# A change to a kernel

A Trainium2 kernel in Tile for eight cores. Each change is traced through the code before it is run; then its result is given, and at the end why.

## The inputs

From the reference program:

~~~python
D_MODEL = 1024
BATCH = 1
SEQ = 512
DEPTH = 1
HEAD_DIM = 64
A_HEADS = 8
A_KV = 2
A_GROUP = A_HEADS // A_KV
A_WINDOW = 128
B_HEADS = 8
B_KV = 2
B_GROUP = B_HEADS // B_KV
CMP_LEN = 32
CMP_STRIDE = 16
CMP_HIDDEN = 256
SLC_LEN = 64
SLC_TOPK = 16
B_WINDOW = 512
Q_BLOCK = 128
REL_BUCKETS = 32
REL_MAX_EXACT = 16
REL_MAX_DIST = 128
PEER_HEADS = 8
PEER_KEYS = 128
PEER_EXPERTS = PEER_KEYS * PEER_KEYS
PEER_QDIM = 256
PEER_HALF = PEER_QDIM // 2
PEER_TOPK = 16
PEER_CHUNK = 128
PLE_DIM = 256
EPS = 1e-6
A_QW = A_HEADS * HEAD_DIM
A_KVW = A_KV * HEAD_DIM
B_QW = B_HEADS * HEAD_DIM
B_KVW = B_KV * HEAD_DIM
IN_SPLIT_SIZES = (A_QW, A_KVW, A_KVW, B_QW, B_KVW, B_KVW, B_KVW, B_KVW, B_KVW, B_KVW, 3 * B_HEADS, 2 * D_MODEL)
IN_COLS = sum(IN_SPLIT_SIZES)
kernel_name = "hybrid_swa_nsa_peer_block"
_drawn_inputs = setup_float32
def setup_float32(seed: int = 0) -> dict:
    key = jax.random.key(0)
    ks = jax.random.split(key, 32)
    f32 = jnp.float32
    def nrm(k, shape, scale):
        return jax.random.normal(k, shape, f32) * scale
    L, D = DEPTH, D_MODEL
    return {
        'x': nrm(ks[0], (BATCH, SEQ, D), 1.0),
        'p': nrm(ks[1], (DEPTH, BATCH, SEQ, PLE_DIM), 1.0),
        'g_mix': 1.0 + nrm(ks[2], (L, D), 0.05),
        'w_in': nrm(ks[3], (L, D, IN_COLS), D ** -0.5),
        'a_sink': nrm(ks[4], (L, A_KV, A_GROUP), 0.5),
        'rel_bias': nrm(ks[5], (REL_BUCKETS, A_HEADS + B_HEADS), 0.5),
        'cmp_pos': nrm(ks[6], (L, CMP_LEN, HEAD_DIM), 0.1),
        'cmp_k_w1': nrm(ks[7], (L, CMP_LEN * HEAD_DIM, CMP_HIDDEN), (CMP_LEN * HEAD_DIM) ** -0.5),
        'cmp_k_w2': nrm(ks[8], (L, CMP_HIDDEN, HEAD_DIM), CMP_HIDDEN ** -0.5),
        'cmp_v_w1': nrm(ks[9], (L, CMP_LEN * HEAD_DIM, CMP_HIDDEN), (CMP_LEN * HEAD_DIM) ** -0.5),
        'cmp_v_w2': nrm(ks[10], (L, CMP_HIDDEN, HEAD_DIM), CMP_HIDDEN ** -0.5),
        'w_up_a': nrm(ks[11], (L, A_QW, D), A_QW ** -0.5),
        'w_up_b': nrm(ks[12], (L, B_QW, D), B_QW ** -0.5),
        'w_o': nrm(ks[13], (L, D, D), D ** -0.5),
        'g_ffn': 1.0 + nrm(ks[14], (L, D), 0.05),
        'peer_wq': nrm(ks[15], (L, D, PEER_HEADS * PEER_QDIM), D ** -0.5),
        'peer_k1': nrm(ks[16], (L, PEER_KEYS, PEER_HALF), PEER_HALF ** -0.5),
        'peer_k2': nrm(ks[17], (L, PEER_KEYS, PEER_HALF), PEER_HALF ** -0.5),
        'peer_u': nrm(ks[18], (L, PEER_EXPERTS, D), D ** -0.5),
        'peer_v': nrm(ks[19], (L, PEER_EXPERTS, D), 0.5),
        'g_ple': 1.0 + nrm(ks[20], (L, D), 0.05),
        'w_ple_gate': nrm(ks[21], (L, D, D), D ** -0.5),
        'w_ple': nrm(ks[22], (L, PLE_DIM, D), PLE_DIM ** -0.5),
        'g_final': 1.0 + nrm(ks[23], (D,), 0.05),
    }
def setup_float32(seed=0):
    import zlib
    import numpy as np
    out = dict(_drawn_inputs(seed))
    spreads = {}
    factors = {'a_sink': 6.374, 'g_ple': 6.548}
    for name, (base, spread) in spreads.items():
        noise = np.random.default_rng([zlib.crc32(name.encode()), seed]).standard_normal(out[name].shape)
        drawn = base * np.exp(spread * noise) if base else spread * noise
        out[name] = __import__('jax').numpy.asarray(drawn.astype(out[name].dtype))
    for name, factor in factors.items():
        out[name] = (out[name] * factor).astype(out[name].dtype)
    return out
def setup_inputs():
    return {k: jnp.asarray(v).astype(jnp.bfloat16) for k, v in setup_float32(0).items()}
~~~

## The kernel

This version passes the check below. Parts that the changes do not touch are left out, as marked.

~~~python
import numpy as np
import ml_dtypes
import concourse.bass as bass
import concourse.tile as tile
from concourse import mybir
from concourse.kernels.custom_comms.mesh import tile_mesh_einops_device
F32 = mybir.dt.float32
BF = mybir.dt.bfloat16
FH = mybir.dt.float16
I32 = mybir.dt.int32
ACT = mybir.ActivationFunctionType
ALU = mybir.AluOpType
# ... lines 13 to 44 left out
def kernel(tc, ins, outs):
    nc = tc.nc
    out = outs[0]
    pid = nc.partition_id()
    grp = nc.snap(pid // 4, min_val=0, max_val=1)
    x = ins["x"][0]
    w_in = ins["w_in"][0]
    def kp(ap, p=128):
        return ap.rearrange("(c p) n -> p c n", p=p)
    E = mybir.EngineType
    SYNC = mybir.DependencyInfo(mybir.DependencyClass.Sync, mybir.DependencyReason.DATA)
    with (
        tc.sbuf_pool(name="big", bufs=1) as big,
        tc.sbuf_pool(name="con", bufs=1) as con,
        tc.sbuf_pool(name="wk", bufs=2) as wk,
        tc.psum_pool(name="ps", bufs=1) as ps,
        tc.manual_schedule(engines={E.PE, E.Activation, E.DVE, E.SP}),
    ):
        def mm_tile(shape, name):
            return ps.tile(shape, F32, name=name, tag="mm", bufs=3)
        def tp_tile(shape, name, dt=BF):
            return ps.tile(shape, dt, name=name, tag="tp", bufs=3)
        def sm_tile(shape, name):
            return ps.tile(shape, F32, name=name, tag="sm", bufs=2)
        def after(ins, dep):
            tc.add_manual_dep(ins.ins, dep.ins.name, SYNC, reason="keep the DMA queue short")
        bulk = []
        def ld(out_, in_, gate=None, depth=None):
            ins = nc.sync.dma_start(out=out_, in_=in_)
            if depth is not None and len(bulk) >= depth:
                after(ins, bulk[-depth])
            if gate is not None:
                after(ins, gate)
            bulk.append(ins)
            return ins
        rel = con.tile([32, 16], BF, name="rel")
        sel_d = nc.inline_tensor(_bias_select(), name="bias_select")
        sel = con.tile([33, 2, 384], BF, name="sel", tag="c_g")
        grow = con.tile([32, 128], BF, name="grow")
# ... lines 84 to 92 stand in the diff
        wcol(0, pid * 64, 64)
        wcol(64, pid * 64 + 768, 64)
        wcol(128, grp * 64 + 512, 64)
        wcol(192, grp * 64 + 1536, 64)
        wcol(256, grp * 64 + 1280, 64)
# ... lines 98 to 102 left out
        ld(wz[:, :, 640:664], kp(w_in[:, 2048:2072]))
        w1 = big.tile([128, 2, 16, 256], BF, name="w1", tag="t16a")
        for j, nm in enumerate(("cmp_k_w1", "cmp_v_w1")):
            for c in range(4):
                ld(w1[:, j, 4 * c:4 * c + 4], kp(ins[nm][0][c * 512:(c + 1) * 512]), depth=4)
        w2 = con.tile([128, 2, 2, 64], BF, name="w2")
        ld(w2[:, 0], kp(ins["cmp_k_w2"][0]))
        ld(w2[:, 1], kp(ins["cmp_v_w2"][0]))
        u_d = ins["peer_u"][0]
        uT = big.tile([128, 16, 8, 128], BF, name="uT")
        us = {}
        def load_u(e, gate=None):
            us[e] = wk.tile([128, 1024], BF, name=f"us{e}", tag="us", bufs=8)[:]
            ld(us[e], u_d[e * 128:(e + 1) * 128, :], depth=3, gate=gate)
        def tr_u(e, eng):
            ups = tp_tile([128, 8, 128], f"ups{e}")
            for c in range(8):
                nc.tensor.transpose(ups[:, c, :], us[e][:, c * 128:(c + 1) * 128], ident[:])
            if eng == "a":
# ... lines 122 to 137 stand in the diff
        wqh = [big.tile([128, 8, 1024], BF, name="wq0", tag="t16e")]
# ... lines 139 to 164 stand in the diff
                                fill=NEG, base=-31, channel_multiplier=1)
        nc.gpsimd.memset(cmask[:, :, 31:32], -1.0e29)
        iota_i = con.tile([128, 128], I32, name="iota_i")
        nc.gpsimd.iota(iota_i[:], pattern=[[1, 128]], base=0, channel_multiplier=0)
        for j, nm in ((1, "g_ffn"), (2, "g_ple")):
            nc.gpsimd.dma_start(out=grow[8 * j:8 * j + 8, :], in_=ins[nm][0].rearrange("(c p) -> c p", p=128))
        nc.gpsimd.dma_start(out=grow[24:32, :], in_=ins["g_final"][:].rearrange("(c p) -> c p", p=128))
        idh = con.tile([128, 128], FH, name="idh")
        nc.vector.tensor_copy(idh[:], ident[:])
        idf = con.tile([128, 128], F32, name="idf")
        nc.vector.tensor_copy(idf[:], ident[:])
        id2 = con.tile([128, 64], FH, name="id2")
        nc.vector.tensor_add(id2[:], ident[:, 0:64], ident[:, 64:128])
        pos_sb = con.tile([32, 64], BF, name="pos_sb")
        nc.gpsimd.dma_start(out=pos_sb[:], in_=ins["cmp_pos"][0])
        sink1 = con.tile([128, 1], BF, name="sink1")
        nc.gpsimd.dma_start(out=sink1[:], in_=ins["a_sink"][0].to_broadcast((128, 1)))
        bA = con.tile([128, 257], BF, name="bA")
        bB = con.tile([128, 512], BF, name="bB")
# ... lines 184 to 196 stand in the diff
                if j == 0:
# ... lines 198 to 217 stand in the diff
            for c in range(nd, 8):
                nc.scalar.mul(hT[:, c, ts], xps[n][:, c, :], gmix[:, c:c + 1])
        for n in range(4):
            xsq = wk.tile([128, 1024], BF, name="xsq", tag="k2", bufs=4)
            nc.scalar.activation(xsq[:], x_sb[:, n, :], ACT.Square, accum_out=ssq[:, n:n + 1])
            nc.scalar.activation(rstd[:, n:n + 1], ssq[:, n:n + 1], ACT.Sqrt, bias=eps[:], scale=1.0 / 1024)
        for n in range(4):
            nc.vector.reciprocal(rstd[:, n:n + 1], rstd[:, n:n + 1])
            xn = wk.tile([128, 1024], FH, name="xn", tag="k2", bufs=4)
            nc.vector.tensor_scalar_mul(xn[:], x_sb[:, n, :], rstd[:, n:n + 1])
# ... lines 228 to 239 stand in the diff
        nc.gpsimd.dma_start(out=kk[:, 1], in_=ins["peer_k2"][0])
        nc.gpsimd.dma_start(out=p_sb[:], in_=ins["p"][0, 0])
        def proj_into(pz, c0, m, t0, t1):
            for c in range(8):
                nc.tensor.matmul(pz[:, t0:t1], lhsT=wz[:, c, c0:c0 + m], rhs=hT[:, c, t0:t1], start=(c == 0), stop=(c == 7))
        def proj(c0, m, halves=1):
            pz = mm_tile([m, 512], f"pz{c0}")
            proj_into(pz, c0, m, 0, 512)
            return pz
        qT = con.tile([128, 512], FH, name="qT", tag="c_a")
        kT = con.tile([128, 512], FH, name="kT", tag="c_e")
        kwT = con.tile([128, 512], FH, name="kwT", tag="c_f")
        vcT = con.tile([64, 512], FH, name="vcT")
        cin = con.tile([128, 2, 16, 31], FH, name="cin", tag="c_b")
        vnat = con.tile([128, 4, 192], FH, name="vnat", tag="c_i")
        eg = con.tile([128, 4, 3], F32, name="eg")
        osn = con.tile([128, 8, 64], FH, name="osn")
        PTc = con.tile([31, 4, 128], FH, name="PTc")
        vc = con.tile([31, 64], FH, name="vc")
        kcT = con.tile([128, 31], FH, name="kcT")
# ... lines 260 to 265 left out
        PP = big.tile([128, 8064], FH, name="PP", tag="t16f")
# ... lines 267 to 275 left out
        def fill_cmp(j, src):
            for l2 in range(2):
                v = src.rearrange("d (b l2) -> d b l2", l2=2)[:, :, l2]
                for lh in range(2):
                    vv = v[:, lh * 8:lh * 8 + 31 * 8].rearrange("d (b l) -> d l b", l=8)
                    nc.gpsimd.tensor_tensor(
                        out=cin[l2 * 64:(l2 + 1) * 64, j, lh * 8:(lh + 1) * 8, :], in0=vv,
                        in1=posT[:, lh * 8:(lh + 1) * 8, l2:l2 + 1].to_broadcast((64, 8, 31)), op=ALU.add)
        def score(i, b):
            nk, k0, na = geo(i)
            qs = slice(i * 128, (i + 1) * 128)
            P = Pt[i]
            o, w, bias, q_, k_, kn = (
                (0, nk, bB[:, 512 - nk:512], qT[64:128, qs], kT[64:128, 0:nk], nk),
# ... lines 290 to 296 stand in the diff
            nc.scalar.activation(P[:, o:o + w], s_[:], ACT.Exp, bias=mx[:, i, b:b + 1], accum_out=den[:, i, b:b + 1])
        def scale_p(i):
            nk, k0, na = geo(i)
            P = Pt[i]
            nc.vector.tensor_mul(den[:, i, 0:2], den[:, i, 0:2], eg[:, i, 1:3])
            nc.vector.reciprocal(den[:, i], den[:, i])
            for b, o, w in ((0, 0, nk), (1, nk, nk), (2, 2 * nk, na)):
                nc.vector.tensor_scalar_mul(P[:, o:o + w], P[:, o:o + w], den[:, i, b:b + 1])
        def trans(i):
            nk, k0, na = geo(i)
            nb = (2 * nk + na) // 128
            P, PT = Pt[i], PTt[i]
            for b0 in range(0, nb, 8):
                n_ = min(8, nb - b0)
                pt = tp_tile([128, n_, 128], f"pt{i}_{b0}", FH)
                for b in range(n_):
                    nc.tensor.transpose(pt[:, b, :], P[:, (b0 + b) * 128:(b0 + b + 1) * 128], idh[:])
                h_ = max(n_ // 2, 1)
                nc.vector.tensor_copy(PT[:, b0:b0 + h_, :], pt[:, 0:h_, :])
                if n_ > h_:
                    nc.scalar.copy(PT[:, b0 + h_:b0 + n_, :], pt[:, h_:n_, :])
        def pv_(i):
            nk, k0, na = geo(i)
            PT, n = PTt[i], i + 1
            ops = sm_tile([128, 128], f"ops{i}")
# ... lines 322 to 329 left out
        pq_ = mm_tile([128, 512], "pq_")
        pk_ = mm_tile([128, 512], "pk_")
# ... lines 332 to 334 left out
        nc.scalar.mul(qT[:], pq_[:], 0.125)
        nc.scalar.copy(kT[:], pk_[:])
        posps = tp_tile([64, 32], "posps")
        nc.tensor.transpose(posps[:], pos_sb[:], ident[0:32, 0:32])
        posT = con.tile([64, 16, 2], F32, name="posT")
        nc.vector.tensor_copy(posT[:], posps[:].rearrange("p (a b) -> p a b", b=2))
        nc.vector.tensor_copy(bA[:, 256:257], sink1[:])
# ... lines 342 to 354 stand in the diff
                                 start=(c == 0), stop=(c == 7))
# ... lines 356 to 377 stand in the diff
        nc.vector.tensor_mul(h2_[:], hv[:], hv[:])
# ... lines 379 to 391 stand in the diff
        nc.scalar.mul(kcT[64:128, :], kcps[64:128, :], 0.5)
        vcps = sm_tile([31, 64], "vcps")
# ... lines 394 to 401 stand in the diff
            nc.tensor.matmul(sc_[:, i, 0:31], lhsT=qT[64:128, i * 128:(i + 1) * 128], rhs=kcT[64:128, :], start=False,
                             stop=(i == 3), skip_group_check=True)
        mxc = con.tile([128, 4], F32, name="mxc")
        dnc = con.tile([128, 4], F32, name="dnc")
        pcf = con.tile([128, 4, 32], F32, name="pcf")
        pch = con.tile([128, 4, 32], FH, name="pch")
# ... lines 408 to 420 stand in the diff
        nc.vector.tensor_copy(PTc[:], pct[:])
        for i in (3, 2, 1, 0):
            pv_(i)
        orc = con.tile([128, 8, 64], FH, name="orc")
        tile_mesh_einops_device(tc, orc[:], osn[:], rearrange="R P S F -> S P R F", replica_groups=GROUPS)
        mgs = con.tile([128, 8, 2, 64], FH, name="mgs", tag="c_c")
        for j in range(2):
            pm = proj(664 + 128 * j, 128)
            em = wk.tile([128, 512], FH, name="em", tag="k2", bufs=4)
            nc.scalar.activation(em[:], pm[:], ACT.Tanh, scale=0.5)
            nc.vector.tensor_scalar(mgs[:, :, j, :], em[:].rearrange("p (s t) -> p s t", s=8), 0.5, 0.5, op0=ALU.mult, op1=ALU.add)
        mgr = con.tile([128, 8, 2, 64], FH, name="mgr")
        f3 = "p s a t -> p s (a t)"
# ... lines 434 to 441 stand in the diff
        nc.vector.tensor_copy(gT[:], gps3[:])
        gffn, gple, gfin = (gT[:, 8 * j:8 * j + 8] for j in (1, 2, 3))
        kkps = tp_tile([128, 2, 128], "kkps")
        for j in range(2):
            nc.tensor.transpose(kkps[:, j, :], kk[:, j, :], ident[:])
        kkT = con.tile([128, 2, 128], BF, name="kkT")
        nc.vector.tensor_copy(kkT[:], kkps[:])
        pps = tp_tile([128, 2, 64], "pps")
        for j in range(2):
# ... lines 451 to 456 stand in the diff
            ya = mm_tile([128, 4, 64], f"ya{h}")
            yb = sm_tile([128, 4, 64], f"yb{h}")
            for c in range(4):
                cc = slice((4 * h + c) * 128, (4 * h + c + 1) * 128)
                for r in range(8):
                    y0 = nc.tensor.matmul(ya[:, c, :], lhsT=wup[0:64, r, cc], rhs=orc[0:64, r, :], start=(r == 0), stop=(r == 7))
                    if h + c + r == 0:
                        first_y = y0
            for c in range(4):
                cc = slice((4 * h + c) * 128, (4 * h + c + 1) * 128)
                for r in range(8):
                    nc.tensor.matmul(yb[:, c, :], lhsT=wup[64:128, r, cc], rhs=orc[64:128, r, :], start=(r == 0), stop=(r == 7))
            mixa = wk.tile([128, 4, 64], F32, name="mixa", tag="k2", bufs=4)
            mixb = wk.tile([128, 4, 64], F32, name="mixb", tag="k2", bufs=4)
            nc.vector.tensor_mul(mixa[:], ya[:], mgr[:, cs, 0, :])
            nc.vector.tensor_mul(mixb[:], yb[:], mgr[:, cs, 1, :])
# ... lines 473 to 480 stand in the diff
            for k in range(8):
                nc.tensor.matmul(x2p[:, c, :], lhsT=wo[:, k, c * 128:(c + 1) * 128], rhs=mix[:, k, :],
                                 start=False, stop=(k == 7))
        def b3(ap2):
            return ap2.unsqueeze(1).to_broadcast((128, 8, 64))
        def gb(g, n=8):
            return g.unsqueeze(2).to_broadcast((128, n, 64))
        x2T = con.tile([128, 8, 64], F32, name="x2T")
        h2T = con.tile([128, 8, 64], FH, name="h2T")
        sq = wk.tile([128, 8, 64], BF, name="sq", tag="k2", bufs=4)
        nc.scalar.activation(sq[:], x2p[:], ACT.Square)
        xg = wk.tile([128, 8, 64], F32, name="xg", tag="k2", bufs=4)
# ... lines 493 to 505 stand in the diff
        pq = con.tile([128, 2, 8, 64], FH, name="pq", tag="c_a")
        V = con.tile([128, 2, 4, 16], F32, name="V")
        def q_half(q4):
            qp = sm_tile([128, 8, 64], f"qp{q4}")
            for jj in range(8):
# ... lines 511 to 513 left out
            nc.scalar.copy(pq[:, :, q4 * 4:(q4 + 1) * 4, :], qp[:].rearrange("p (h f) t -> p f h t", f=2))
        def s_half(q4):
            sps = tp_tile([128, 2, 2, 128], f"rs{q4}", F32)
# ... lines 517 to 521 left out
            sp = wk.tile([128, 4, 128], F32, name=f"sp{q4}", tag="k2", bufs=4)
            nc.vector.scalar_tensor_tensor(out=sp[:].bitcast(I32), in0=sps[:].rearrange("p f g n -> p (f g) n").bitcast(I32), scalar=-128,
                                           in1=iota_i[:].unsqueeze(1).to_broadcast((128, 4, 128)),
                                           op0=ALU.bitwise_and, op1=ALU.bitwise_or)
            sp2 = wk.tile([128, 4, 128], F32, name=f"sp2{q4}", tag="k2", bufs=4)
            vs = [V[:, f, 2 * q4 + g2, :] for f in range(2) for g2 in range(2)]
            for n in range(4):
                nc.vector.max(out=vs[n][:, 0:8], in_=sp[:, n, :])
            for n in range(4):
                nc.vector.match_replace(out=sp2[:, n, :], in_to_replace=vs[n][:, 0:8], in_values=sp[:, n, :], imm_value=-3.0e38)
# ... lines 532 to 544 stand in the diff
        def act_e(e):
            ap_ = mm_tile([128, 8, 64], f"ap{e}")
            for c in range(8):
                a0 = nc.tensor.matmul(ap_[:], lhsT=uT[:, e, c, :], rhs=hall[:, :, c, :], start=(c == 0), stop=(c == 7))
# ... lines 549 to 560 stand in the diff
        cand = con.tile([128, 4, 54], F32, name="cand", tag="c_g")
        pay = con.tile([128, 4, 54], I32, name="pay", tag="c_h0")
        o = 0
        for a0, a1, nb in ((0, 1, 16), (1, 2, 8), (2, 4, 5), (4, 8, 3), (8, 16, 1)):
            na = a1 - a0
            shp = (128, 4, na, nb)
            for dst, src, op in ((cand, V, ALU.add), (pay, Ix, ALU.bitwise_or)):
                nc.vector.tensor_tensor(
                    out=dst[:, :, o:o + na * nb].rearrange("p g (a b) -> p g a b", b=nb),
                    in0=src[:, 0, :, a0:a1].unsqueeze(3).to_broadcast(shp),
                    in1=src[:, 1, :, 0:nb].unsqueeze(2).to_broadcast(shp), op=op)
# ... lines 572 to 574 left out
        def top16(dst, src, nm):
            c2 = wk.tile([128, 4, 54], F32, name=f"c2{nm}", tag="c2", bufs=1)
# ... lines 577 to 582 left out
        top16(SC, cand, "a")
        nc.vector.scalar_tensor_tensor(out=cand[:], in0=cand[:], scalar=1.0e-6, in1=SC[:, :, 15:16].to_broadcast((128, 4, 54)),
                                       op0=ALU.add, op1=ALU.subtract)
        gd = con.tile([128, 4, 16], F32, name="gd")
        nc.vector.tensor_tensor(out=gd[:], in0=SC[:], in1=SC[:, :, 0:1].to_broadcast((128, 4, 16)), op=ALU.subtract)
# ... lines 588 to 593 stand in the diff
        SPi = SP[:].bitcast(I32)
        i1i = con.tile([128, 4, 16], I32, name="i1i")
        i2i = con.tile([128, 4, 16], I32, name="i2i")
        nc.vector.tensor_scalar(i2i[:], SPi, 127, None, op0=ALU.bitwise_and)
        nc.vector.tensor_scalar(i1i[:], SPi, 0x3F80, 7, op0=ALU.bitwise_and, op1=ALU.logical_shift_right)
        gs = con.tile([128, 4], F32, name="gs")
        nc.vector.tensor_reduce(gs[:], ge[:], axis=AX.X, op=ALU.add)
        nc.vector.reciprocal(gs[:], gs[:])
        Xm = con.tile([128, 3, 2, 64], FH, name="Xm", tag="c_h1")
        nc.gpsimd.memset(Xm[:], 0.0)
        for hp in range(2):
            pr = slice(hp * 64, hp * 64 + 64)
            v4 = lambda q: Xm[pr, q, hp, :].rearrange("p (g k) -> p g k", g=4)
# ... lines 607 to 614 stand in the diff
        T3 = con.tile([128, 3, 64], FH, name="T3", tag="c_i")
        nc.vector.tensor_copy(T3[:], tps[:])
        ohm = big.tile([128, 2, 2, 128, 16], FH, name="ohm", tag="t16d")
# ... lines 618 to 644 stand in the diff
        def w_mult(e, q0, q1):
            a4 = act[:, e, :].rearrange("p (r q t) -> p r q t", r=8, q=4)[:, :, q0:q1, :]
            nc.vector.tensor_mul(a4, a4, Gr[:, q0:q1, :, e, :].rearrange("p q r t -> p r q t"))
        for e in range(16):
# ... lines 649 to 651 left out
        x3T = con.tile([128, 8, 64], F32, name="x3T", tag="c_b")
        g3 = con.tile([128, 8, 64], BF, name="g3", tag="c_e")
        sq3 = con.tile([128, 8, 64], BF, name="sq3", tag="c_f")
        snd_a = big.tile([128, 4096], FH, name="snd_a", tag="t16b")
        rcv_a = big.tile([128, 4096], FH, name="rcv_a", tag="t8a")
        snd_t, rcv_t, snds = [], [], {}
        for h, dcs in enumerate(((0, 1), (2, 3), (4, 5), (6,), (7,))):
            sl = slice(dcs[0] * 512, (dcs[-1] + 1) * 512)
            snd_t.append(snd_a[:, sl].rearrange("p (s d t) -> p s d t", s=8, t=64))
            rcv_t.append(rcv_a[:, sl].rearrange("p (r d t) -> p r d t", r=8, t=64))
            for d, dc in enumerate(dcs):
                snds[dc] = snd_t[h][:, :, d, :]
        sgp = tp_tile([128, 8, 64], "sgp", F32)
        st3 = tp_tile([128, 64], "st3", F32)
        zero = con.tile([128, 512], BF, name="zero", tag="c_a")
        nc.gpsimd.memset(zero[:], 0.0)
        nc.tensor.matmul(sgp[:].rearrange("p c t -> p (c t)"), lhsT=ident[:], rhs=zero[:], start=True, stop=False, skip_group_check=True)
        last_o = []
        PIECES = ((0, 1), (2, 3), (4, 5), (6,), (7,))
        def out_dc(dc):
            op_ = mm_tile([128, 512], f"op{dc}")
# ... lines 673 to 678 left out
            else:
                nc.scalar.copy(snds[dc], o3)
# ... lines 681 to 683 left out
        def sum_piece(h):
            n = len(PIECES[h])
            ks = slice(PIECES[h][0], PIECES[h][0] + n)
            sp_ = sm_tile([128, n, 64], f"xs{h}")
            for r in range(8):
                nc.tensor.matmul(sp_[:], lhsT=idh[:], rhs=rcv_t[h][:, r], start=(r == 0), stop=(r == 7))
            nc.vector.tensor_add(x3T[:, ks, :], sp_[:], x2T[:, ks, :])
            nc.scalar.activation(sq3[:, ks, :], x3T[:, ks, :], ACT.Square)
            nc.vector.tensor_tensor(out=g3[:, ks, :], in0=x3T[:, ks, :], in1=gb(gple[:, ks], n), op=ALU.mult)
        def gate_piece(h):
            for k in PIECES[h]:
                for c in range(8):
# ... lines 696 to 702 stand in the diff
        pwp = sm_tile([128, 8, 64], "pwp")
        for c in range(8):
            for k in range(2):
                nc.tensor.matmul(pwp[:, c, :], lhsT=wple[:, k, c * 128:(c + 1) * 128], rhs=pT[:, k, :], start=(k == 0), stop=(k == 1))
        pwT = con.tile([128, 8, 64], F32, name="pwT", tag="c_c")
        nc.scalar.mul(pwT[:], pwp[:], 0.5)
# ... lines 709 to 728 left out
        gate_piece(3)
        sum_piece(4)
        gate_piece(4)
        rs3 = wk.tile([128, 64], F32, name="rs3", tag="rs")
# ... lines 733 to 750 stand in the diff
        nc.scalar.activation(rs4[:], st4[:], ACT.Sqrt, bias=eps[0:64], scale=1.0 / 1024)
        nc.vector.reciprocal(rs4[:], rs4[:])
# ... lines 753 to 765 stand in the diff
~~~

## The check

Each version is built for the chip and then run in the instruction-level simulator with its race detector on. The run must end, and the outputs must be finite and agree with the reference within bounds. A version can fail by a data race, a semaphore race, a deadlock, NaN or inf, wrong values, a read of memory that it has not written, or a refusal by the build. The simulator fills memory that was never written with NaN and refuses most reads of bytes that still belong to an earlier tile. Tile gives a tile its slot at its first write; tiles of one tag take their slots in the order in which the code first writes them, while other ready work may be reordered; a deadlock over slots is found when the kernel is built. The race detector takes semaphore waits and drains, with what follows from them, as order. Queue order serves between TensorE's matmuls and transposes, except in the row-tile case below; on another engine it does not order a compute instruction's write after an earlier compute instruction's read, whatever the distance. It also counts as data races, when nothing orders them, two engines on one PSUM bank and 32-partition quadrant, reads included; two matmuls from different row tiles of one tiling mode into one bank and quadrant; and two Pool instructions in which different Q7 cores both read or both write the same 16 partitions, the cores being counted from each operand's start partition. A wait on an engine's compute instruction covers its earlier compute instructions. Most reads of SBUF or PSUM bytes last written under another tensor's name are refused, padding included.

## Change 1, to the kernel above

~~~diff
--- before.py
+++ after.py
@@ -84,9 +84,10 @@
         x_sb = big.tile([128, 4, 1024], BF, name="x_sb", tag="t8a")
         for n in range(4):
             ld(x_sb[:, n, :], x[n * 128:(n + 1) * 128, :])
+            if n == 1:
+                nc.sync.dma_start(out=grow[0:8, :], in_=ins["g_mix"][0].rearrange("(c p) -> c p", p=128))
         nc.sync.dma_start(out=rel[:], in_=ins["rel_bias"][:, :])
         nc.sync.dma_start(out=sel[:], in_=sel_d[:])
-        nc.sync.dma_start(out=grow[0:8, :], in_=ins["g_mix"][0].rearrange("(c p) -> c p", p=128))
         wz = big.tile([128, 8, 920], BF, name="wz", tag="t16d")
         def wcol(dst, src, n):
             ld(wz[:, :, dst:dst + n], kp(w_in[:, bass.ds(src, n)]))
@@ -122,16 +123,14 @@
                 nc.scalar.copy(uT[:, e], ups[:])
             else:
                 nc.vector.tensor_copy(uT[:, e], ups[:])
+        wup = big.tile([128, 8, 1024], BF, name="wup", tag="t16b")
+        for j, nm in enumerate(("w_up_a", "w_up_b")):
+            for c in range(4):
+                ld(wup[64 * j:64 * j + 64, 2 * c:2 * c + 2], kp(ins[nm][0][c * 128:(c + 1) * 128], 64), depth=3)
         for c in range(2):
             for j in range(2):
                 ld(wz[:, 4 * c:4 * c + 4, 664 + 128 * j:792 + 128 * j],
                    kp(w_in[c * 512:(c + 1) * 512, bass.ds(pid * 128 + 2072 + 1024 * j, 128)]), depth=3)
-        for e in range(4):
-            load_u(e)
-        wup = big.tile([128, 8, 1024], BF, name="wup", tag="t16b")
-        for j, nm in enumerate(("w_up_a", "w_up_b")):
-            for c in range(4):
-                ld(wup[64 * j:64 * j + 64, 2 * c:2 * c + 2], kp(ins[nm][0][c * 128:(c + 1) * 128], 64), depth=3)
         wo = big.tile([128, 8, 1024], BF, name="wo", tag="t16c")
         for c in range(8):
             ld(wo[:, c:c + 1], kp(ins["w_o"][0][c * 128:(c + 1) * 128]), depth=3)
@@ -139,26 +138,28 @@
         def load_wq(j, gate=None):
             for c in range(8):
                 ld(wqh[j][:, c:c + 1], kp(ins["peer_wq"][0])[:, c:c + 1, j * 1024:(j + 1) * 1024], depth=3, gate=gate)
+        for e in range(2):
+            load_u(e)
         load_wq(0)
+        for e in range(2, 4):
+            load_u(e)
         eps = con.tile([128, 1], F32, name="eps")
         nc.vector.memset(eps[:], EPS)
         junk = con.tile([128, 1], F32, name="junk")
         def preload(func):
             nc.scalar.activation(junk[:], eps[:], func)
         preload(ACT.Sqrt)
-        warm = con.tile([128, 512], BF, name="warm", tag="c_i")
-        nc.vector.memset(warm[:], 0.0)
-        wps = mm_tile([128, 512], "wps")
+        ones = con.tile([128, 512], BF, name="ones")
+        nc.vector.memset(ones[:], 1.0)
         def warm_up(n):
+            wps = ps.tile([128, 512], F32, name="wps", tag="sm", bufs=2)
             for _ in range(n):
-                nc.tensor.matmul(wps[:], lhsT=warm[:, 0:128], rhs=warm[:], start=True, stop=True)
+                nc.tensor.matmul(wps[:], lhsT=ones[:, 0:128], rhs=ones[:], start=True, stop=True)
         warm_up(9)
         ident = con.tile([128, 128], BF, name="ident")
         nc.vector.memset(ident[:], 1.0)
         nc.gpsimd.affine_select(out=ident[:], in_=ident[:], pattern=[[-1, 128]], compare_op=ALU.is_equal,
                                 fill=0.0, base=0, channel_multiplier=1)
-        ones = con.tile([128, 128], BF, name="ones")
-        nc.vector.memset(ones[:], 1.0)
         cmask = con.tile([128, 4, 32], BF, name="cmask")
         nc.vector.memset(cmask[:], 0.0)
         nc.gpsimd.affine_select(out=cmask[:], in_=cmask[:], pattern=[[128, 4], [-16, 32]], compare_op=ALU.is_ge,
@@ -184,13 +185,13 @@
         def bias_tiles():
             tabb = con.tile([33, 2, 128], BF, name="tabb")
             nc.vector.memset(tabb[32:33], 1.0)
-            nc.vector.tensor_copy(tabb[0:32, 0, :], rel[:, bass.ds(pid, 1)].to_broadcast((32, 128)))
-            nc.vector.tensor_copy(tabb[0:32, 1, :], rel[:, bass.ds(pid + 8, 1)].to_broadcast((32, 128)))
+            nc.scalar.copy(tabb[0:32, 0, :], rel[:, bass.ds(pid, 1)].to_broadcast((32, 128)))
+            nc.scalar.copy(tabb[0:32, 1, :], rel[:, bass.ds(pid + 8, 1)].to_broadcast((32, 128)))
             for j in (1, 0):
                 eps_ps = sm_tile([128, 384], f"eps_ps{j}")
                 nc.tensor.matmul(eps_ps[:], lhsT=tabb[:, j, :], rhs=sel[:, 1 - j, :], start=True, stop=True)
                 er = con.tile([128, 384], BF, name=f"erow{j}", tag=f"c_h{j}")
-                nc.vector.tensor_copy(er[:], eps_ps[:])
+                nc.scalar.copy(er[:], eps_ps[:])
                 scr = nc.dram_tensor(f"bias_scr{j}", [128, 384], BF, kind="Internal")
                 nc.gpsimd.dma_start(out=scr[:], in_=er[:])
                 skew = bass.AP(tensor=scr, offset=127, ap=[[383, 128], [1, 256]])
@@ -198,20 +199,16 @@
                     nc.gpsimd.dma_start(out=bA[:, 0:256], in_=skew)
                 else:
                     nc.gpsimd.dma_start(out=bB[:, 256:512], in_=skew)
-                    nc.vector.tensor_copy(bB[:, 0:256], er[:, 0:1].to_broadcast((128, 256)))
+                    nc.scalar.copy(bB[:, 0:256], er[:, 0:1].to_broadcast((128, 256)))
         kk = con.tile([128, 2, 128], BF, name="kk")
         xo = con.tile([64, 1024], BF, name="xo", tag="c_d")
         p_sb = con.tile([64, 256], BF, name="p_sb")
-        gps = tp_tile([128, 8], "gps")
-        nc.tensor.transpose(gps[:], grow[0:8, :], ident[0:8, 0:8])
-        gmix = con.tile([128, 8], F32, name="gmix")
-        nc.vector.tensor_copy(gmix[:], gps[:])
         hT = big.tile([128, 8, 512], FH, name="hT", tag="t8b")
         ssq = con.tile([128, 4], F32, name="ssq")
         rstd = con.tile([128, 4], F32, name="rstd")
         xps = {}
         def x_evac(n):
-            nd = (8, 8, 6, 4)[n]
+            nd = (8, 8, 7, 5)[n]
             ts = slice(n * 128, (n + 1) * 128)
             nc.vector.tensor_tensor(out=hT[:, 0:nd, ts], in0=xps[n][:, 0:nd],
                                     in1=gmix[:, 0:nd].unsqueeze(2).to_broadcast((128, nd, 128)), op=ALU.mult)
@@ -228,12 +225,17 @@
             xps[n] = tp_tile([128, 8, 128], f"xps{n}", FH)
             for c in range(8):
                 nc.tensor.transpose(xps[n][:, c, :], xn[:, c * 128:(c + 1) * 128], idh[:])
+            if n == 1:
+                gps = tp_tile([128, 8], "gps")
+                nc.tensor.transpose(gps[:], grow[0:8, :], ident[0:8, 0:8])
+                gmix = con.tile([128, 8], F32, name="gmix")
+                nc.vector.tensor_copy(gmix[:], gps[:])
+                bias_tiles()
             warm_up(3)
             if n:
                 x_evac(n - 1)
-            if n == 1:
-                bias_tiles()
         x_evac(3)
+        warm_up(2)
         preload(ACT.Exp)
         nc.gpsimd.dma_start(out=xo[:], in_=x[bass.ds(pid * 64, 64), :])
         nc.gpsimd.dma_start(out=kk[:, 0], in_=ins["peer_k1"][0])
@@ -290,7 +292,7 @@
                 (nk, nk, bB[:, 512 - nk:512], qT[64:128, qs], kwT[64:128, 0:nk], nk),
                 (2 * nk, na + 1, bA[:, 256 - na:257], qT[0:64, qs], kT[0:64, k0:nk], na),
             )[b]
-            s_ = mm_tile([128, w], f"s{i}_{b}")
+            s_ = tp_tile([128, w], f"s{i}_{b}", F32) if b == 2 else mm_tile([128, w], f"s{i}_{b}")
             nc.tensor.matmul(s_[:], lhsT=ident[:], rhs=bias, start=True, stop=False, skip_group_check=True)
             nc.tensor.matmul(s_[:, 0:kn], lhsT=q_, rhs=k_, start=False, stop=True, skip_group_check=True)
             nc.vector.tensor_reduce(mx[:, i, b:b + 1], s_[:], axis=AX.X, op=ALU.max, negate=True)
@@ -342,13 +344,10 @@
         pz = proj(256, 128)
         nc.scalar.copy(kwT[:], pz[:])
         fill_cmp(0, kwT[0:64, :])
-        score(3, 0)
-        score(3, 2)
         pz = proj(384, 64)
         nc.scalar.copy(vcT[:], pz[:])
         fill_cmp(1, vcT[:])
-        score(3, 1)
-        for n in range(4):
+        def values(n):
             pv = sm_tile([128, 216], f"pv{n}")
             for c in range(8):
                 nc.tensor.matmul(pv[:], lhsT=hT[:, c, n * 128:(n + 1) * 128], rhs=wz[:, c, 448:664],
@@ -356,22 +355,29 @@
             nc.scalar.copy(vnat[:, n, :], pv[:, 0:192])
             nc.scalar.activation(eg[:, n, :], pv[:, 192:216].rearrange("p (j h) -> p j h", h=8)[:, :, bass.ds(pid, 1)],
                                  ACT.Exp, scale=-1.0)
+        score(3, 0)
+        score(3, 2)
         score(2, 0)
+        values(0)
+        score(2, 2)
+        score(3, 1)
+        values(1)
         score(2, 1)
+        values(2)
+        score(1, 0)
+        values(3)
         nc.vector.tensor_scalar_add(eg[:], eg[:], 1.0)
         scale_p(3)
-        score(2, 2)
         hps = sm_tile([128, 2, 2, 32], "hps")
         for j in range(2):
             for hh in range(2):
                 for lp in range(16):
                     nc.tensor.matmul(hps[:, j, hh, 0:31], lhsT=w1[:, j, lp, hh * 128:(hh + 1) * 128], rhs=cin[:, j, lp, :],
                                      start=(lp == 0), stop=(lp == 15))
-        score(1, 0)
+        score(1, 2)
+        trans(3)
         scale_p(2)
         score(1, 1)
-        trans(3)
-        score(1, 2)
         hv = con.tile([128, 4, 31], F32, name="hv")
         nc.vector.tensor_copy(hv[:], hps[:].rearrange("p a b c -> p (a b) c")[:, :, 0:31])
         h2_ = con.tile([128, 4, 31], F32, name="h2_")
@@ -379,13 +385,12 @@
         nc.vector.tensor_scalar(h2_[:], h2_[:], 0.044715, 1.0, op0=ALU.mult, op1=ALU.add)
         nc.vector.tensor_mul(h2_[:], h2_[:], hv[:])
         nc.scalar.activation(h2_[:], h2_[:], ACT.Tanh, scale=0.7978845608028654)
+        score(0, 0)
+        score(0, 1)
+        hid = con.tile([128, 4, 31], FH, name="hid")
+        nc.vector.scalar_tensor_tensor(out=hid[:], in0=h2_[:], scalar=1.0, in1=hv[:], op0=ALU.add, op1=ALU.mult)
         trans(2)
         scale_p(1)
-        hid = con.tile([128, 4, 31], FH, name="hid")
-        nc.vector.scalar_tensor_tensor(out=hid[:], in0=h2_[:], scalar=1.0, in1=hv[:], op0=ALU.add, op1=ALU.mult)
-        score(0, 0)
-        score(0, 1)
-        score(0, 2)
         kcps = sm_tile([128, 31], "kcps")
         for hh in range(2):
             nc.tensor.matmul(kcps[64:128, :], lhsT=w2[:, 0, hh, :], rhs=hid[:, hh, :], start=(hh == 0), stop=(hh == 1))
@@ -394,8 +399,8 @@
         for hh in range(2):
             nc.tensor.matmul(vcps[:], lhsT=hid[:, 2 + hh, :], rhs=w2[:, 1, hh, :], start=(hh == 0), stop=(hh == 1))
         nc.scalar.mul(vc[:], vcps[:], 0.5)
+        score(0, 2)
         trans(1)
-        scale_p(0)
         sc_ = sm_tile([128, 4, 32], "sc_")
         nc.tensor.matmul(sc_[:], lhsT=ident[:], rhs=cmask[:], start=True, stop=False, skip_group_check=True)
         for i in range(4):
@@ -408,13 +413,13 @@
         nc.vector.tensor_reduce(mxc[:], sc_[:], axis=AX.X, op=ALU.max)
         nc.vector.tensor_tensor(out=pcf[:], in0=sc_[:], in1=mxc[:].unsqueeze(2).to_broadcast((128, 4, 32)), op=ALU.subtract)
         nc.scalar.activation(pcf[:], pcf[:], ACT.Exp)
-        trans(0)
+        scale_p(0)
         nc.vector.tensor_reduce(dnc[:], pcf[:], axis=AX.X, op=ALU.add)
         nc.vector.tensor_mul(dnc[:], dnc[:], eg[:, :, 0])
         nc.vector.reciprocal(dnc[:], dnc[:])
         nc.vector.tensor_tensor(out=pch[:], in0=pcf[:], in1=dnc[:].unsqueeze(2).to_broadcast((128, 4, 32)), op=ALU.mult)
-        tr_u(0, "a")
-        tr_u(1, "v")
+        warm_up(2)
+        trans(0)
         pct = tp_tile([31, 4, 128], "pct", FH)
         for i in range(4):
             nc.tensor.transpose(pct[:, i, :], pch[:, i, 0:31], idh[:])
@@ -434,8 +439,6 @@
         tile_mesh_einops_device(tc, mgr[:].rearrange(f3), mgs[:].rearrange(f3), rearrange="R P S F -> S P R F",
                                 replica_groups=GROUPS, stream="m")
         preload(ACT.Sqrt)
-        tr_u(2, "v")
-        tr_u(3, "a")
         gps3 = tp_tile([128, 32], "gps3")
         nc.tensor.transpose(gps3[:], grow[:], ident[0:32, 0:32])
         gT = con.tile([128, 32], F32, name="gT")
@@ -451,6 +454,7 @@
             nc.tensor.transpose(pps[:, j, :], p_sb[:, j * 128:(j + 1) * 128], ident[0:64, 0:64])
         pT = con.tile([128, 2, 64], BF, name="pT")
         nc.vector.tensor_copy(pT[:], pps[:])
+        tr_u(0, "a")
         mix = con.tile([128, 8, 64], FH, name="mix")
         for h in range(2):
             cs = slice(4 * h, 4 * h + 4)
@@ -473,8 +477,9 @@
             nc.vector.tensor_add(mix[:, cs, :], mixa[:], mixb[:])
         wqh.append(big.tile([128, 8, 1024], BF, name="wq1", tag="t16f"))
         load_wq(1, gate=first_y)
-        for e in range(4, 16):
+        for e in range(4, 8):
             load_u(e)
+        tr_u(1, "v")
         x2p = mm_tile([128, 8, 64], "x2p")
         for c in range(8):
             nc.tensor.matmul(x2p[:, c, :], lhsT=xo[:, c * 128:(c + 1) * 128], rhs=ident[0:64, 0:64], start=True, stop=False)
@@ -493,13 +498,14 @@
         nc.vector.tensor_tensor(out=xg[:], in0=x2p[:], in1=gb(gffn), op=ALU.mult)
         st = sm_tile([128, 64], "st_ffn")
         for c in range(8):
-            nc.tensor.matmul(st[:], lhsT=ones[:], rhs=sq[:, c, :], start=(c == 0), stop=(c == 7))
+            nc.tensor.matmul(st[:], lhsT=ones[:, 0:128], rhs=sq[:, c, :], start=(c == 0), stop=(c == 7))
         rs = wk.tile([128, 64], F32, name="rs")
         nc.scalar.activation(rs[:], st[:], ACT.Sqrt, bias=eps[:], scale=1.0 / 1024)
         nc.vector.reciprocal(rs[:], rs[:])
         nc.vector.tensor_tensor(out=h2T[:], in0=xg[:], in1=b3(rs[:]), op=ALU.mult)
         nc.scalar.copy(x2T[:], x2p[:])
         preload(ACT.Gelu_apprx_tanh)
+        tr_u(2, "v")
         hall = big.tile([128, 8, 8, 64], FH, name="hall", tag="t8a")
         tile_mesh_einops_device(tc, hall[:].rearrange("p r c t -> p r (c t)"), h2T[:].rearrange("p c t -> p (c t)"),
                                 repeat="R P F -> S P R F", replica_groups=GROUPS)
@@ -532,13 +538,11 @@
             for n in range(4):
                 nc.vector.max(out=vs[n][:, 8:16], in_=sp2[:, n, :])
         q_half(0)
-        tr_u(4, "v")
-        tr_u(5, "v")
+        tr_u(3, "v")
         s_half(0)
         q_half(1)
-        tr_u(6, "a")
+        tr_u(4, "a")
         s_half(1)
-        tr_u(7, "a")
         iota_r = big.tile([128, 128, 16], FH, name="iota_r", tag="t8b")
         nc.gpsimd.tensor_copy(iota_r[:], iota_i[:].unsqueeze(2).to_broadcast((128, 128, 16)))
         act = big.tile([128, 16, 512], FH, name="act", tag="t16e")
@@ -549,12 +553,15 @@
             nc.scalar.activation(act[:, e, :], ap_[:].rearrange("p r t -> p (r t)"), ACT.Gelu_apprx_tanh)
             return a0
         first_a = act_e(0)
+        for e in range(8, 16):
+            load_u(e)
         v_h = [big.tile([128, 8, 1024], BF, name=f"v{j}", tag=t) for j, t in ((0, "t16a"), (1, "t16c"))]
         for e in range(16):
             ld(v_h[e // 8][:, e % 8:e % 8 + 1, :], kp(ins["peer_v"][0])[:, e:e + 1, :], depth=3, gate=first_a)
-        for e in range(1, 4):
-            act_e(e)
-            tr_u(7 + e, "a")
+        act_e(1)
+        tr_u(5, "a")
+        act_e(2)
+        tr_u(6, "a")
         Ix = con.tile([128, 2, 4, 16], I32, name="Ix")
         nc.vector.tensor_scalar(Ix[:, 0], V[:, 0].bitcast(I32), 127, 7, op0=ALU.bitwise_and, op1=ALU.logical_shift_left)
         nc.vector.tensor_scalar(Ix[:, 1], V[:, 1].bitcast(I32), 127, None, op0=ALU.bitwise_and)
@@ -588,6 +595,8 @@
         ge = con.tile([128, 4, 16], F32, name="ge")
         nc.scalar.activation(ge[:], gd[:], ACT.Exp)
         preload(ACT.Gelu_apprx_tanh)
+        act_e(3)
+        tr_u(7, "a")
         candi = cand[:].bitcast(I32)
         nc.vector.scalar_tensor_tensor(out=candi, in0=candi, scalar=-16384, in1=pay[:], op0=ALU.bitwise_and, op1=ALU.bitwise_or)
         top16(SP, cand, "b")
@@ -607,8 +616,7 @@
             nc.vector.tensor_copy(v4(0), i1i[pr])
             nc.vector.tensor_copy(v4(1), i2i[pr])
             nc.vector.tensor_tensor(out=v4(2), in0=ge[pr], in1=gs[pr].unsqueeze(2).to_broadcast((64, 4, 16)), op=ALU.mult)
-        act_e(4)
-        tr_u(11, 'a')
+        tr_u(8, "a")
         tps = sm_tile([128, 3, 64], "tps")
         for q in range(3):
             nc.tensor.matmul(tps[:, q, :], lhsT=Xm[:, q].rearrange("p a b -> p (a b)"), rhs=id2[:], start=True, stop=True)
@@ -618,27 +626,39 @@
         Gs = big.tile([128, 4, 8, 16, 16], FH, name="Gs", tag="t16b")
         Gr = big.tile([128, 4, 8, 16, 16], FH, name="Gr", tag="t16f")
         f4 = "p s i t -> p s (i t)"
+        act_e(4)
+        tr_u(9, "a")
         act_e(5)
-        tr_u(12, "a")
-        act_e(6)
-        tr_u(13, "a")
+        tr_u(10, "a")
         for q in range(4):
             oh = ohm[:, q % 2]
             tb = lambda k: T3[:, k, 16 * q:16 * q + 16].unsqueeze(1).to_broadcast((128, 128, 16))
             nc.vector.tensor_tensor(out=oh[:, 0], in0=iota_r[:], in1=tb(0), op=ALU.is_equal)
             nc.vector.tensor_tensor(out=oh[:, 0], in0=oh[:, 0], in1=tb(2), op=ALU.mult)
             nc.vector.tensor_tensor(out=oh[:, 1], in0=iota_r[:], in1=tb(1), op=ALU.is_equal)
+            es = iter(((6, 7), (8, 9), (10, 11), (12, 13))[q])
             for t4 in range(4):
                 gp = sm_tile([128, 4, 128], f"gp{q}_{t4}")
                 for tt in range(4):
                     t = t4 * 4 + tt
                     nc.tensor.matmul(gp[:, tt, :], lhsT=oh[:, 1, :, t], rhs=oh[:, 0, :, t], start=True, stop=True)
-                nc.scalar.copy(Gs[:, q, :, :, t4 * 4:t4 * 4 + 4].rearrange("p s i t -> p (s i) t"), gp[:].rearrange("p t i -> p i t"))
+                g_out = Gs[:, q, :, :, t4 * 4:t4 * 4 + 4].rearrange("p s i t -> p (s i) t")
+                if q == 3 and t4 % 2:
+                    nc.vector.tensor_copy(g_out, gp[:].rearrange("p t i -> p i t"))
+                else:
+                    nc.scalar.copy(g_out, gp[:].rearrange("p t i -> p i t"))
+                if t4 == 1:
+                    e = next(es)
+                    act_e(e)
+                    if 5 + e < 16:
+                        tr_u(5 + e, "a")
             tile_mesh_einops_device(tc, Gr[:, q].rearrange(f4), Gs[:, q].rearrange(f4), rearrange="R P S F -> S P R F", replica_groups=GROUPS)
-            for e in ((7, 8), (9, 10), (11,), (12, 13, 14, 15))[q]:
-                act_e(e)
-                if e in (7, 8):
-                    tr_u(7 + e, "a")
+            e = next(es)
+            act_e(e)
+            if 5 + e < 16:
+                tr_u(5 + e, "a")
+        act_e(14)
+        act_e(15)
         wple = big.tile([128, 2, 1024], BF, name="wple", tag="t8b")
         ld(wple[:], kp(ins["w_ple"][0]), depth=2)
         wg = big.tile([128, 8, 1024], BF, name="wg", tag="t16d")
@@ -696,7 +716,7 @@
                     nc.tensor.matmul(sgp[:, c, :], lhsT=wg[:, k, c * 128:(c + 1) * 128], rhs=g3[:, k, :],
                                      start=False, stop=(k == 7), skip_group_check=True)
             for k in PIECES[h]:
-                nc.tensor.matmul(st3[:], lhsT=ones[:], rhs=sq3[:, k, :], start=(k == 0), stop=(k == 7), skip_group_check=True)
+                nc.tensor.matmul(st3[:], lhsT=ones[:, 0:128], rhs=sq3[:, k, :], start=(k == 0), stop=(k == 7), skip_group_check=True)
         out_dc(0)
         for c in range(8):
             ld(wg[:, c:c + 1], kp(ins["w_ple_gate"][0][c * 128:(c + 1) * 128]), depth=2, gate=last_o[0])
@@ -733,18 +753,25 @@
         nc.scalar.activation(rs3[:], st3[:], ACT.Sqrt, bias=eps[:], scale=1.0 / 1024)
         preload(ACT.Tanh)
         nc.vector.reciprocal(rs3[:], rs3[:])
+        x4T = wk.tile([128, 8, 64], F32, name="x4T", tag="k2", bufs=4)
         sg = wk.tile([128, 8, 64], F32, name="sg", tag="k2", bufs=4)
-        nc.vector.tensor_tensor(out=sg[:], in0=sgp[:], in1=b3(rs3[:]), op=ALU.mult)
-        nc.scalar.activation(sg[:], sg[:], ACT.Tanh, scale=0.5)
+        sq4 = wk.tile([128, 8, 64], BF, name="sq4", tag="k2", bufs=4)
+        yT = wk.tile([128, 8, 64], BF, name="yT", tag="k2", bufs=4)
+        st4 = sm_tile([64, 1], "st4")
+        hs = (slice(0, 4), slice(4, 8))
+        for c in hs:
+            nc.vector.tensor_tensor(out=sg[:, c], in0=sgp[:, c], in1=rs3[:].unsqueeze(1).to_broadcast((128, 4, 64)), op=ALU.mult)
+            nc.scalar.activation(sg[:, c], sg[:, c], ACT.Tanh, scale=0.5)
+        for c in hs:
+            nc.vector.scalar_tensor_tensor(out=sg[:, c], in0=sg[:, c], scalar=1.0, in1=pwT[:, c], op0=ALU.add, op1=ALU.mult)
+            nc.vector.tensor_add(x4T[:, c], sg[:, c], x3T[:, c])
+            nc.scalar.activation(sq4[:, c], x4T[:, c], ACT.Square)
+            nc.vector.tensor_tensor(out=yT[:, c], in0=x4T[:, c], in1=gb(gfin[:, c], 4), op=ALU.mult)
         preload(ACT.Sqrt)
-        x4T = wk.tile([128, 8, 64], F32, name="x4T", tag="k2", bufs=4)
-        nc.vector.scalar_tensor_tensor(out=sg[:], in0=sg[:], scalar=1.0, in1=pwT[:], op0=ALU.add, op1=ALU.mult)
-        nc.vector.tensor_add(x4T[:], sg[:], x3T[:])
-        sq4 = wk.tile([128, 8, 64], BF, name="sq4", tag="k2", bufs=4)
-        nc.scalar.activation(sq4[:], x4T[:], ACT.Square)
-        yT = wk.tile([128, 8, 64], F32, name="yT", tag="k2", bufs=4)
-        nc.vector.tensor_tensor(out=yT[:], in0=x4T[:], in1=gb(gfin), op=ALU.mult)
-        st4 = sm_tile([64, 1], "st4")
+        yps = [ps.tile([64, 4, 128], BF, name=f"yps{h}", tag="mm", bufs=3) for h in range(2)]
+        for h in range(2):
+            for c in range(4):
+                nc.tensor.transpose(yps[h][:, c, :], yT[:, 4 * h + c, :], ident[:])
         for c in range(8):
             nc.tensor.matmul(st4[:], lhsT=sq4[:, c, :], rhs=ones[:, 0:1], start=(c == 0), stop=(c == 7))
         rs4 = wk.tile([64, 1], F32, name="rs4")
@@ -753,13 +780,10 @@
         yo = con.tile([64, 1024], BF, name="yo", tag="c_d")
         yall = big.tile([64, 2, 8, 512], BF, name="yall", tag="t16b")
         for h in range(2):
-            yps = mm_tile([64, 4, 128], f"yps{h}")
-            for c in range(4):
-                nc.tensor.transpose(yps[:, c, :], yT[:, 4 * h + c, :], idf[:])
             yh = yo[:, h * 512:(h + 1) * 512]
             if h == 0:
-                nc.vector.tensor_scalar_mul(yh, yps[:].rearrange("p c d -> p (c d)"), rs4[:])
+                nc.vector.tensor_scalar_mul(yh, yps[h][:].rearrange("p c d -> p (c d)"), rs4[:])
             else:
-                nc.scalar.mul(yh, yps[:].rearrange("p c d -> p (c d)"), rs4[:])
+                nc.scalar.mul(yh, yps[h][:].rearrange("p c d -> p (c d)"), rs4[:])
             tile_mesh_einops_device(tc, yall[:, h], yh, repeat="R P F -> S P R F", replica_groups=GROUPS, stream=f"y{h}")
             nc.sync.dma_start(out=out[0].rearrange("(r t) d -> t r d", r=8)[:, :, h * 512:(h + 1) * 512], in_=yall[:, h])
~~~

### Trace

1. Inventory, in the diff's order.
- The `grow[0:8]` load moves between x tiles 1 and 2 on SP. `wup` loads move earlier (t16b), and `load_u(0..3)` is split around `load_wq(0)`.
- `warm` (c_i) goes. `ones` becomes [128, 512]. `wps` becomes an "sm" tile for each `warm_up`.
- `bias_tiles` copies move from DVE to ACT. `gps`/`gmix` move into trip n == 1, where `bias_tiles()` now runs ahead of `warm_up(3)`. `nd` becomes (8, 8, 7, 5).
- `score` with b == 2 takes a "tp" bank. The scores, `values`, `scale_p` and `trans` are reordered.
- `tr_u`, `load_u` and `act_e` are reordered. Half of the q == 3 `Gs` copies go to DVE.
- The tail runs in halves. `yT` is BF, and `yps` are two BF "mm" tiles.

2. Start-up: is `gmix` written before its first read? Trip n=0 transposes `xps[0]`, then runs `warm_up(3)`; `if n:` is false. Trip n=1 transposes `xps[1]`, `gps` and copies `gmix`, then `x_evac(0)` reads it. The "tp" banks hold xps0, xps1 and gps: three of three, and none waits for a later reader. Trip n=2 takes the bank of gps or of xps0, both released by instructions written earlier. Trip n=3 has xps2 live plus xps3. `gps` reads `grow[0:8]`, written by the SP DMA under the same tile name.

3. `wps` in "sm": each call writes one 2 KiB bank and nothing reads it. After `warm_up(9)` and the first `warm_up(3)`, `bias_tiles` takes eps_ps1 and eps_ps0, each evacuated by `nc.scalar.copy(er[:], eps_ps[:])`. The bank total is mm 3 + tp 3 + sm 2 = 8, unchanged. The late `warm_up(2)`, after `pch`, comes when `sc_` has had its last read (the `pcf` subtraction) and `vcps` has been copied, so a bank is available.

4. `bias_tiles` on ACT: are the operands legal? `rel[:, bass.ds(pid, 1)]` as an ACT input has a register offset, as the `eg` activation also has. The step-0 broadcast lies along the free dimension. ACT may read F32 in PSUM at its element alignment. Row 32 of `tabb` is still set by the DVE memset. For j == 1 the order on ACT is tabb copies, er copy, then bB copy; PE's `eps_ps` matmul lies between the first two and needs only tabb and `sel`. No ACT instruction there waits for a later one.

5. `ones` as [128, 512]: every printed matmul that took `ones[:]` now takes `ones[:, 0:128]`, and `st4` takes `ones[:, 0:1]`. Growth is 1024 − 256 = 768 B per partition. c_i stays sized by `vnat`, 4·192·2 = 1536 B, so dropping `warm` frees nothing. The total cannot be formed because of left-out tiles; growth is small.

6. Scores. With `na` = 256, w = 257 floats = 1028 B, within a bank. Order: (3,0) (3,2) (2,0) (2,2) (3,1) (2,1) (1,0), then `eg` plus one, then `scale_p(3)`; all of row 3 and all four `values` precede it. (1,2), `trans(3)`, `scale_p(2)`: row 2 is complete. (1,1), (0,0), (0,1), `trans(2)`, `scale_p(1)`: row 1 is complete. (0,2), `trans(1)`, then `scale_p(0)` and `trans(0)`. Each `trans(i)` follows its `scale_p(i)`, and `pv_` follows all. (3,1) reads `kwT`, copied earlier. The regions of `Pt` and `PTt` are set in left-out lines.

7. Do those scores starve a pool? Each score's bank is released by its own Exp, written at once. `trans(3)` has 10 blocks: two "tp" banks, each evacuated in line. `hps` and `kcps` are among the "sm" tiles, and `hv` has copied `hps` before `kcps`. `hid` is written on DVE after the Tanh and before `kcps` reads it. Nothing needs a bank whose release comes later on the same queues.

8. The "us" slots, eight of them. Loads 0–3, then 4–7, fill distinct slots. `load_u(8)` needs `tr_u(0)`, and `load_u(12)` needs `tr_u(4)`: both are written before `act_e(0)`. `load_u(13)` needs `tr_u(5)`, `load_u(14)` `tr_u(6)` and `load_u(15)` `tr_u(7)`, all written after the load. Is there a cycle? SP stops at load 13 until PE reaches `tr_u(5)`, after `act_e(1)`; that needs uT[1] and `hall`, not SP. `tr_u(7)` follows `act_e(3)`, `ge` and a Gelu preload, which rest on V, Ix and top16. No printed dependency of these is an SP load behind 15. The passing version also wrote load 12 ahead of `tr_u(4)`, so queues do advance separately across such a pair. `tr_u(8)` then needs load 8, already issuable. The v loads behind are gated by `first_a`, already run, and first read only in `out_dc`.

9. Is each uT[e] written before `act_e(e)`? `tr_u` 0 to 4 come before `act_e(0)`. 5 and 6 follow `act_e(1)` and `act_e(2)`, 7 follows `act_e(3)`, then 8, 9, 10 precede the loop. q=0: act 6, tr 11, act 7, tr 12. q=1: act 8, tr 13, act 9, tr 14. q=2: act 10, tr 15, act 11, and 5 + 11 = 16 stops. q=3: 12, 13; then 14 and 15. All sixteen transposes occur once and precede their use. The iterator yields exactly two per q.

10. `Gs` copies on DVE for q=3, t4 = 1 and 3. `g_out` is (128, 128, 4), and so is `gp` rearranged. FH goes to SBUF, F32 comes from PSUM. Each `gp` tile is copied out by one engine, and a later tile in its "sm" bank waits for that copy, so ACT and DVE do not meet in one. DVE has just built `oh` for q=3, whose slot q=1 PE matmuls have read; those precede in PE order. The mesh after reads both engines' writes, which Tile tracks.

11. Tail. k2 first writes: sg, x4T, sq4, yT: four live in four slots, as many as before. Both halves of `sg` are written before the second loop reads them. `gb(gfin[:, c], 4)` gives (128, 4, 64). `yT` BF and `ident` BF into BF `yps`: the transpose keeps the input dtype, as the Trainium skill's PSUM page requires. Each output is 128 BF columns, even and 4-byte aligned, so the same page's two-slot write lands properly. Two `yps` banks of three in "mm": DVE reads h=0 and ACT h=1, in different banks. Does BF `yT` cost accuracy? One added rounding of about 2^-9 before an output rounded to BF anyway.

12. Moved SP loads: `wup`, `wq0` and `wo` are first users of t16b, t16e and t16c among printed tiles, so they wait for no earlier tile's slot; their `depth=3` waits apply. `load_u(0..1)` before `load_wq(0)` feeds `tr_u(0)`, placed later. `load_wq(1)` still waits for `first_y` and for `PP` to release t16f, both ahead of anything that needs `wq1`.

13. Weighing. No step found a wait that cannot be met, an unwritten read or an illegal operand. The riskiest access is `load_u(13..15)` placed ahead of the `tr_u(5..7)` that free their slots; it closes because `act_e(1)`, `tr_u(5)` to `act_e(3)`, `tr_u(7)` need no later SP load. Residual risk lies in left-out lines and the space total. The forecast is a pass.

Verdict before the run: it passes the check (chance of passing: 82 in 100).

### Result

The version passed the check.

## Why change 1 passed

A near version deadlocked:

~~~text
concourse.bass_interp.DeadlockException: Deadlock detected!
Tile iota_r_1301 (needed by I-1302, InstTensorCopy from kernel.py::549) is waiting for a slot of tag 't8b' of pool 'big' (bufs=1); all of that tag's slots are held by hT_253.
Tile pv1_483 (needed by I-484, InstMatmult from kernel.py::355) is waiting for a slot of tag 'sm' of pool 'ps' (bufs=2); all of that tag's slots are held by pv0_462, wps_212.
Tile vnat_369 (needed by I-471, InstTensorCopy from kernel.py::357) is waiting for a slot of tag 'c_i' of pool 'con' (bufs=1); all of that tag's slots are held by warm_210.
[cut]
~~~

From that version to this one:

~~~diff
--- before.py
+++ after.py
@@ -150,10 +150,10 @@
             nc.scalar.activation(junk[:], eps[:], func)
         preload(ACT.Sqrt)
-        warm = con.tile([128, 512], BF, name="warm", tag="c_i")
-        nc.vector.memset(warm[:], 0.0)
-        wps = ps.tile([128, 512], F32, name="wps", tag="sm", bufs=2)
+        ones = con.tile([128, 512], BF, name="ones")
+        nc.vector.memset(ones[:], 1.0)
         def warm_up(n):
+            wps = ps.tile([128, 512], F32, name="wps", tag="sm", bufs=2)
             for _ in range(n):
-                nc.tensor.matmul(wps[:], lhsT=warm[:, 0:128], rhs=warm[:], start=True, stop=True)
+                nc.tensor.matmul(wps[:], lhsT=ones[:, 0:128], rhs=ones[:], start=True, stop=True)
         warm_up(9)
         ident = con.tile([128, 128], BF, name="ident")
@@ -161,6 +161,4 @@
         nc.gpsimd.affine_select(out=ident[:], in_=ident[:], pattern=[[-1, 128]], compare_op=ALU.is_equal,
                                 fill=0.0, base=0, channel_multiplier=1)
-        ones = con.tile([128, 128], BF, name="ones")
-        nc.vector.memset(ones[:], 1.0)
         cmask = con.tile([128, 4, 32], BF, name="cmask")
         nc.vector.memset(cmask[:], 0.0)
@@ -501,5 +499,5 @@
         st = sm_tile([128, 64], "st_ffn")
         for c in range(8):
-            nc.tensor.matmul(st[:], lhsT=ones[:], rhs=sq[:, c, :], start=(c == 0), stop=(c == 7))
+            nc.tensor.matmul(st[:], lhsT=ones[:, 0:128], rhs=sq[:, c, :], start=(c == 0), stop=(c == 7))
         rs = wk.tile([128, 64], F32, name="rs")
         nc.scalar.activation(rs[:], st[:], ACT.Sqrt, bias=eps[:], scale=1.0 / 1024)
@@ -719,5 +717,5 @@
                                      start=False, stop=(k == 7), skip_group_check=True)
             for k in PIECES[h]:
-                nc.tensor.matmul(st3[:], lhsT=ones[:], rhs=sq3[:, k, :], start=(k == 0), stop=(k == 7), skip_group_check=True)
+                nc.tensor.matmul(st3[:], lhsT=ones[:, 0:128], rhs=sq3[:, k, :], start=(k == 0), stop=(k == 7), skip_group_check=True)
         out_dc(0)
         for c in range(8):
~~~

The easiest place to break was the warm-up, because the change adds `warm_up(2)` after `pch`, later in PE's order than every `values(n)`. What that call reads and writes must hold no slot that `values` needs. Here it reads `ones`, a tile with no shared tag, and each call makes its own `wps`, so the earlier ones are free once their matmuls end.

The near version made one `wps` (tag "sm", two slots) outside `warm_up` and read `warm` (tag "c_i", one slot). Both stayed live until the late call. The message shows the result: `pv1_483` waits for "sm", held by `pv0_462` and `wps_212`, and `vnat_369` waits for "c_i", held by `warm_210`. By the code, `pv0` is freed only after its copy into `vnat`; `vnat` waits for `warm`, whose last readers stand behind the `pv1` matmuls on PE. The wait for `iota_r`, held off by `hT`, is likely downstream, since `values` reads `hT`.

The deciding rule, from the message and code: a tile keeps its slot until its last accessor. In the kernel before the change, `warm` shared "c_i" too, but the last `warm_up` stood in the x loop, ahead of `vnat`, and `wps` was an "mm" tile. Whether moving `wps` alone suffices: not run.

On a chip. No chip run of this version is shown, and a pass in the simulator leaves that open.

The trace in hindsight. The forecast was right. Step 3 came closest to deciding it: it sees `wps` as an "sm" tile for each call and checks that a bank is free for the late `warm_up(2)`. It does not ask what a single `wps` would have held. Step 5 takes the removal of `warm` as a matter of space only, though it also frees "c_i" for `vnat`; the last step names the u loads as the riskiest access instead.

Steps 5 and 6 rest in part on left-out lines (the space total, `Pt`, `PTt`, `geo`). The pass settles, for the build and simulator only, the space total, the order of `load_u(13..15)` before `tr_u(5..7)`, and the bf16 `yT`.

To carry over. When a warm-up or other filler call is added later in an engine's order, check every tile it reads or writes: a shared-tag tile made once stays live until that last call, and a tile that must be written before that engine reaches the call can never get the slot it holds.
